# A change to a kernel

A Trainium2 kernel in raw Bass. Each change is traced through the code before it is run; then its result is given, and at the end why.

## The inputs

From the reference program:

~~~python
D_MODEL = 1024
BATCH = 1
SEQ = 2048
DEPTH = 1
DEC_BATCH = 8
DEC_SEQ = 4
PAST_LEN = 2048
PAGE_SIZE = 128
CHUNK = 128
A_GROUPS = 4
A_WIDTH = D_MODEL // 2
A_GROUP_DIM = A_WIDTH // A_GROUPS
HEAD_DIM = 64
B_HEADS = (D_MODEL // 2) // HEAD_DIM
B_KV_HEADS = 2
B_GROUP = B_HEADS // B_KV_HEADS
WINDOW = 128
ROPE_THETA = 10000.0
N_BRANCH = 2
N_GROUPS = 4
EXPERTS_PER_GROUP = 8
N_EXPERTS = N_GROUPS * EXPERTS_PER_GROUP
TOP_K = 2
EXPERT_HIDDEN = D_MODEL // 4
MOE_BLOCK = 128
EPS = 1e-6
Q_WIDTH = B_HEADS * HEAD_DIM
KV_WIDTH = B_KV_HEADS * HEAD_DIM
PROJ_SPLITS = [A_WIDTH, 2 * A_WIDTH, 2 * A_WIDTH + Q_WIDTH, 2 * A_WIDTH + Q_WIDTH + KV_WIDTH, 2 * A_WIDTH + Q_WIDTH + 2 * KV_WIDTH]
PROJ_COLS = 2 * A_WIDTH + Q_WIDTH + 2 * KV_WIDTH + N_BRANCH * D_MODEL
kernel_name = "gated_parallel_chunkmlp_swa_hmoe_step"
_drawn_inputs = setup_inputs
def setup_inputs(seed: int = 0) -> dict:
    key = jax.random.key(seed)
    ks = jax.random.split(key, 32)
    f32 = jnp.float32
    def nrm(k, shape, scale=1.0):
        return jax.random.normal(k, shape, f32) * scale
    L = DEPTH
    D = D_MODEL
    cw = min(WINDOW, PAST_LEN)
    return {
        'x_prompt': nrm(ks[0], (BATCH, SEQ, D)),
        'x_sample': nrm(ks[1], (DEC_BATCH, DEC_SEQ, D)),
        'cache_k': nrm(ks[2], (L, DEC_BATCH, cw, B_KV_HEADS, HEAD_DIM)),
        'cache_v': nrm(ks[3], (L, DEC_BATCH, cw, B_KV_HEADS, HEAD_DIM)),
        'c_prompt': nrm(ks[4], (BATCH, D)),
        'c_sample': nrm(ks[5], (DEC_BATCH, D)),
        'w_ada': nrm(ks[6], (L, D, 6 * D), 0.5 * D ** -0.5),
        'b_ada': nrm(ks[7], (L, 6 * D), 0.02),
        'norm1_g': 1.0 + nrm(ks[8], (L, D), 0.02),
        'w_in': nrm(ks[9], (L, D, PROJ_COLS), D ** -0.5),
        'ln_v_g': 1.0 + nrm(ks[10], (L, A_WIDTH), 0.02),
        'ln_v_b': nrm(ks[11], (L, A_WIDTH), 0.02),
        'w_s': nrm(ks[12], (L, A_GROUPS, CHUNK, CHUNK), CHUNK ** -0.5),
        'b_s': 1.0 + nrm(ks[13], (L, A_GROUPS, CHUNK), 0.02),
        'attn_sinks': nrm(ks[14], (L, B_HEADS), 0.5),
        'w_pa': nrm(ks[15], (L, A_WIDTH, D), A_WIDTH ** -0.5),
        'w_pb': nrm(ks[16], (L, Q_WIDTH, D), Q_WIDTH ** -0.5),
        'w_o': nrm(ks[17], (L, D, D), D ** -0.5),
        'norm2_g': 1.0 + nrm(ks[18], (L, D), 0.02),
        'w_rg': nrm(ks[19], (L, D, N_GROUPS), D ** -0.5),
        'b_rg': nrm(ks[20], (L, N_GROUPS), 0.01),
        'w_re': nrm(ks[21], (L, D, N_EXPERTS), D ** -0.5),
        'b_re': nrm(ks[22], (L, N_EXPERTS), 0.01),
        'w_gate': nrm(ks[23], (L, N_EXPERTS, D, EXPERT_HIDDEN), D ** -0.5),
        'w_up': nrm(ks[24], (L, N_EXPERTS, D, EXPERT_HIDDEN), D ** -0.5),
        'w_down': nrm(ks[25], (L, N_EXPERTS, EXPERT_HIDDEN, D), EXPERT_HIDDEN ** -0.5),
        'normf_g': 1.0 + nrm(ks[26], (D,), 0.02),
    }
def setup_inputs(seed=0):
    import zlib
    import numpy as np
    out = dict(_drawn_inputs(seed))
    spreads = {}
    factors = {'cache_k': 2.884,
     'norm1_g': 2.69,
     'ln_v_g': 2.686,
     'ln_v_b': 2.755,
     'b_s': 8.0,
     'attn_sinks': 63.882,
     'norm2_g': 5.338,
     'b_rg': 8.0,
     'b_re': 8.0,
     'normf_g': 7.669}
    for name, (base, spread) in spreads.items():
        noise = np.random.default_rng([zlib.crc32(name.encode()), seed]).standard_normal(out[name].shape)
        drawn = base * np.exp(spread * noise) if base else spread * noise
        out[name] = __import__('jax').numpy.asarray(drawn.astype(out[name].dtype))
    for name, factor in factors.items():
        out[name] = (out[name] * factor).astype(out[name].dtype)
    return out
~~~

## The kernel

This version passes the check below. Parts that the changes do not touch are left out, as marked.

~~~python
from contextlib import ExitStack
import numpy as np
import concourse.bass as bass
from concourse import mybir
F32 = mybir.dt.float32
F32R = mybir.dt.float32r
I32 = mybir.dt.int32
U32 = mybir.dt.uint32
ALU = mybir.AluOpType
ACT = mybir.ActivationFunctionType
AX_X = mybir.AxisListType.X
P = 128
D = 1024
KD = D // P
SEQ = 2048
PAST = 2048
DEC_B, DEC_T = 8, 4
MS = DEC_B * DEC_T
NT = SEQ // P
TOKENS = SEQ + MS
AW = 512
GROUPS_A = 4
HD = 64
NH = 8
NKV = 2
NC = NH // NKV
# ... lines 27 to 30 left out
HALF = HD // 2
EPS = 1e-6
MIX_COLS = 2 * AW + NH * HD + 2 * NKV * HD
GATE_A, GATE_B = MIX_COLS, MIX_COLS + D
MASKED = -1.0e30
# ... lines 36 to 41 left out
class Count:
    def __init__(self, tile, per):
        self.base, self.n, self.per = tile * per, 0, per
    def next(self):
        self.n += 1
        assert self.n <= self.per
        return self.base + self.n
    def all(self):
        assert self.n == self.per
def constants():
    inv = np.power(10000.0, -2.0 * np.arange(HALF) / HD).astype(np.float32)
    pos = np.concatenate([np.arange(SEQ), np.tile(PAST + np.arange(DEC_T), DEC_B)]).astype(np.float32)
# ... lines 54 to 63 left out
    t = (np.arange(P) % DEC_T)[:, None]
    mask_s = np.full((P, P + DEC_T), MASKED, np.float32)
    mask_s[:, :P][k >= t] = 0.0
    mask_s[:, P:][np.arange(DEC_T)[None, :] <= t] = 0.0
# ... lines 68 to 73 left out
    return {"rope": rope, "mask": mask.reshape(P, 4 * P), "mask_s": mask_s, "small": small, "before": tri,
            "ident": np.eye(P, dtype=np.float32)}
def program(nc, a, outs):
    stack = ExitStack()
    with stack:
        def dram(name, shape, dt=F32):
            return nc.dram_tensor(name, shape, dt).ap()
        s = {
            "ada": dram("ada_rows", (1 + DEC_B, 6 * D)),
# ... lines 83 to 91 left out
        kept = {
            "counts": stack.enter_context(nc.sbuf_tensor("expert_counts", [P, NE], F32)),
            "ident": stack.enter_context(nc.sbuf_tensor("identity", [P, P], F32)),
            "c_t": stack.enter_context(nc.sbuf_tensor("silu_c_T", [P, KD, 1 + DEC_B], F32)),
# ... lines 96 to 118 left out
def condition(nc, a, s, kept, wa):
    CH = 256
    NCH = 2 * D // CH
    assert NCH == KD and (SHIFT1, SCALE1) == (0, 1)
    BUFS = 4
    with ExitStack() as ctx:
        sb, sem = tools(nc, ctx)
        ps = banks(nc, ctx, "cond")
        R = 1 + DEC_B
# ... lines 128 to 131 left out
        rows = sb("ada_sums", [R, 2 * D])
# ... lines 133 to 141 left out
        def _(sp):
# ... lines 143 to 145 left out
            for n in range(NCH):
                if n == BUFS:
                    sp.dma_start(rows[:, :], a["b_ada"][0:1, 0:2 * D].to_broadcast([R, 2 * D])).then_inc(b_in, 16)
                    sp.dma_start(gains[:, :], a["norm1_g"][0:1, :].to_broadcast([R, D])).then_inc(b_in, 16)
# ... lines 150 to 154 left out
            sp.dma_start(s["ada"][:, 0:2 * D], rows[:, :]).then_inc(stored, 16)
# ... lines 156 to 170 left out
        def _(dve):
# ... lines 172 to 178 left out
            for n in range(NCH):
# ... lines 180 to 183 left out
                at = slice(n * CH, (n + 1) * CH)
                nc.vector.tensor_tensor(rows[:, at], ps[1 + n % 2][0:R, 0:CH], rows[:, at], ALU.add).then_inc(row_ready, 1)
            dve.wait_ge(row_ready, NCH)
            part = rows[:, SCALE1 * D:(SCALE1 + 1) * D]
# ... lines 188 to 211 left out
def sweep_mixers(nc, a, s, kept, wa, outs):
    k_prompt, v_prompt, k_sample, v_sample, chunk_v = outs[2:]
    with ExitStack() as ctx:
        sb, sem = tools(nc, ctx)
        ps = banks(nc, ctx, "mix")
# ... lines 217 to 223 left out
        t1 = sb("rope_cos_part", [P, AW])
        t2 = sb("rope_sin_part", [P, AW])
        qr = sb("q_rotated", [P, NC, NKV, HD])
        kr = sb("k_rotated", [P, NKV * HD])
        qT = sb("qT", [P, NC, P])
        kT = sb("kT_prev_cur", [P, 2, P])
        vv = sb("v_prev_cur_next", [P, 3, NKV * HD])
# ... lines 231 to 236 left out
        rope = sb("rope_rows", [P, 2 * HD])
        mask = sb("masks", [P, 2, 2 * P])
        mask_s = sb("mask_sample", [P, P + DEC_T])
        ws = sb("w_s_rows", [P, GROUPS_A, P])
        wsT = sb("w_s_T", [P, GROUPS_A, P])
        ws_s = sb("w_s_sample_rows", [MS, GROUPS_A, MS])
        wsT_s = sb("w_s_sample_T", [MS, GROUPS_A, MS])
        bs = sb("b_s_cols", [P, GROUPS_A])
        bs_s = sb("b_s_sample", [MS, GROUPS_A])
        sink = sb("sink_rows", [P, NH])
        sink_s = sb("sink_sample", [P, NKV])
        tiny = sb("tiny", [P, 64])
        stats = sb("ln_stats", [P, 8])
        half = sb("minus_half", [P, 1])
        sq = sb("squares", [P, D])
        x_in, rope_in, const_in, mod_in = sem("x_in"), sem("rope_in"), sem("const_in"), sem("mod_in")
        sample_in = sem("sample_consts_in")
        d_front, d_back, d_norm = sem("dve_front_steps"), sem("dve_back_steps"), sem("dve_norm_steps")
        mean_sq, var_eps, half_ready = sem("mean_sq"), sem("var_eps"), sem("half_ready")
        k_moved, v_moved = sem("k_moved"), sem("v_moved")
        sumsq, rrms, h_ready = sem("sumsq"), sem("rrms"), sem("h_ready")
        h_turned, hi_ready, lo_ready = sem("h_turned"), sem("h_hi_ready"), sem("h_lo_ready")
        q_done, kv_done, v_done, u_done = sem("q_proj"), sem("kv_proj"), sem("v_proj"), sem("u_proj")
        q_parts, k_parts, qk_rot = sem("q_parts"), sem("k_parts"), sem("qk_rotated")
        vb_ready, v_gelu, u_gelu = sem("vb_ready"), sem("v_gelu"), sem("u_gelu")
        ln_ready, lnr_in, lnr = sem("v_n_ready"), sem("ln_var"), sem("ln_rstd")
        qk_turned, qT_ready, kT_ready = sem("qk_turned"), sem("qT_ready"), sem("kT_ready")
        scored, masked, maxed, probs = sem("scored"), sem("masked"), sem("maxed"), sem("probs")
        p_turned, pT_a, pT_d = sem("probs_turned"), sem("pT_act"), sem("pT_dve")
        weighed, pv_done, obT_hi, obT_lo = sem("probs_weighed"), sem("pv"), sem("obT_hi"), sem("obT_lo")
        mixed, oa_ready, oa_turned, oaT_hi, oaT_lo = (sem("mixed"), sem("out_a"), sem("oa_turned"), sem("oaT_hi"), sem("oaT_lo"))
        stored_h, stored_oa, stored_ob, stored_kv = sem("stored_h"), sem("stored_oa"), sem("stored_ob"), sem("stored_kv")
        ws_zeroed, ws_ready, ws_turned, wsT_ready = sem("w_s_zeroed"), sem("w_s_ready"), sem("w_s_turned"), sem("w_s_T_ready")
        cache_in, vnew_in = sem("cache_in"), sem("v_new_in")
        smp_turned, smp_scored, smp_dve, smp_max, smp_out = [sem(f"sample_{n}") for n in ("turned", "pe", "dve", "max", "out")]
        passed = sem("waits_passed")
        block = ctx.enter_context(nc.Block())
        S = NT
        def tok(ap, i, m):
            return ap[bass.ds(i * P, m), :] if not isinstance(i, int) else ap[i * P:i * P + m, :]
# ... lines 277 to 284 stand in the diff
        v_new = pT[0:DEC_T, 4:12, :]
        @block.sync
        def _(sp):
            sp.dma_start(x[:, :], a["x_prompt"][0, 0:P, :]).then_inc(x_in, 16)
            sp.dma_start(mod[:, 0, :], s["ada"][0:1, SCALE1 * D:(SCALE1 + 1) * D].to_broadcast([P, D])).then_inc(mod_in, 16)
            sp.dma_start(mod[:, 1, :], s["ada"][0:1, SHIFT1 * D:(SHIFT1 + 1) * D].to_broadcast([P, D])).then_inc(mod_in, 16)
            sp.dma_start(rope[:, :], a["rope"][0:P, :]).then_inc(rope_in, 16)
            sp.dma_start(ws[:, :, :], a["w_s"][0].rearrange("g i j -> i g j")).then_inc(const_in, 16)
            sp.dma_start(ln[:, 0, :], a["ln_v_g"][0:1, :].to_broadcast([P, AW])).then_inc(const_in, 16)
            sp.dma_start(ln[:, 1, :], a["ln_v_b"][0:1, :].to_broadcast([P, AW])).then_inc(const_in, 16)
            sp.dma_start(mask[:, :, :], a["mask"].rearrange("p (n k) -> p n k", n=2)).then_inc(const_in, 16)
            sp.dma_start(sink[:, :], a["attn_sinks"][0:1, :].to_broadcast([P, NH])).then_inc(const_in, 16)
            with nc.allow_non_contiguous_dma(reason="a few small transposed vectors, once"):
                sp.dma_start(bs[:, :], a["b_s"][0].rearrange("g i -> i g")).then_inc(const_in, 16)
            def sample_constants():
                sp.wait_ge(ws_zeroed, 1)
                for b in range(DEC_B):
                    at = slice(b * DEC_T, (b + 1) * DEC_T)
                    sp.dma_start(ws_s[at, :, at], a["w_s"][0, :, 0:DEC_T, 0:DEC_T].rearrange("g i j -> i g j")).then_inc(cache_in, 16)
                for n, part in enumerate((SCALE1, SHIFT1)):
                    sp.dma_start(mod_s[:, n, :], s["ada"][1:1 + DEC_B, part * D:(part + 1) * D].unsqueeze(1)
                                 .to_broadcast([DEC_B, DEC_T, D])).then_inc(sample_in, 16)
                sp.dma_start(mask_s[:, :], a["mask_s"]).then_inc(sample_in, 16)
                with nc.allow_non_contiguous_dma(reason="a few small transposed vectors, once"):
                    for g in range(GROUPS_A):
# ... lines 310 to 319 stand in the diff
                for n in range(2):
                    dst = s["hT"][bass.ds(i, 1), :, n * D:(n + 1) * D] if not isinstance(i, int) else s["hT"][i:i + 1, :, n * D:(n + 1) * D]
                    sp.dma_start(dst.rearrange("o p (k m) -> p (o k) m", m=P)[:, :, 0:m], hT[n][:, :, 0:m].bitcast(F32)).then_inc(stored_h, 16)
            def rows_b(i):
                sp.wait_ge(obT_lo, i + 1)
                dst = s["oT"][bass.ds(i, 1), 1, :, :] if not isinstance(i, int) else s["oT"][i:i + 1, 1, :, :]
                sp.dma_start(dst.rearrange("o p c -> p (o c)"), obT[:, :, :].rearrange("p n c -> p (n c)").bitcast(F32)).then_inc(stored_ob, 16)
            def rows_a(i, m):
                sp.wait_ge(oaT_lo, i + 1)
                dst = s["oT"][bass.ds(i, 1), 0, :, :] if not isinstance(i, int) else s["oT"][i:i + 1, 0, :, :]
                if m == P:
                    sp.dma_start(dst.rearrange("o p c -> p (o c)"), oaT[:, :, :].rearrange("p n c -> p (n c)").bitcast(F32)).then_inc(stored_oa, 16)
                else:
                    sp.dma_start(dst.rearrange("o p (c m) -> p (o c) m", m=P)[:, :, 0:m],
                                 oaT[:, :, :].rearrange("p n (k m) -> p (n k) m", m=P)[:, :, 0:m].bitcast(F32)).then_inc(stored_oa, 16)
            def ahead(i):
                sp.wait_ge(h_turned, i)
                sp.dma_start(x[:, :], tok(a["x_prompt"][0], i, P)).then_inc(x_in, 16)
            def angles(i, m):
                sp.wait_ge(k_parts, i)
                sp.dma_start(rope[0:m, :], tok(a["rope"], i, m)).then_inc(rope_in, 16)
# ... lines 341 to 357 left out
            for t, src in ((ck, "cache_k"), (cv, "cache_v")):
                sp.dma_start(t, a[src][0].rearrange("b r g d -> r b (g d)")).then_inc(cache_in, 16)
            stores(NT - 1, P)
            rows_a(NT - 2, P)
            angles(S, MS)
            sp.wait_ge(qk_rot, NT)
# ... lines 364 to 367 left out
            stores(S, MS)
            rows_a(NT - 1, P)
            rows_b(NT - 1)
            sp.wait_ge(qk_rot, S + 1)
            sp.wait_ge(vb_ready, S + 1)
# ... lines 373 to 376 left out
            sp.dma_start(v_new, v_sample[0].rearrange("b t g d -> t b (g d)")).then_inc(vnew_in, 16)
            sp.wait_ge(ln_ready, S + 1)
            sp.dma_start(chunk_v[0].rearrange("b t w -> (b t) w"), v[0:MS, :]).then_inc(stored_kv, 16)
            rows_a(S, MS)
            sp.wait_ge(obT_lo, S + 1)
            sp.dma_start(s["oT"][S, 1].rearrange("p (c m) -> p c m", m=P)[:, :, 0:MS],
# ... lines 383 to 388 left out
        def _(pool):
            pool.memset(half[:, :], -0.5).then_inc(half_ready, 1)
            pool.memset(ws_s[:, :, :], 0.0).then_inc(ws_zeroed, 1)
            pool.memset(kT[:, 0, :], 0.0).then_inc(ws_zeroed, 1)
            pool.memset(vv[:, 0:2, :], 0.0).then_inc(ws_zeroed, 1)
            pool.wait_ge(half_ready, 1)
            def rms_root(i, m):
# ... lines 396 to 398 left out
                pool.tensor_tensor(tiny[0:m, 2:3], tiny[0:m, 1:2], half[0:m, :], ALU.pow).then_inc(rrms, 1)
            def ln_root(i, m):
# ... lines 401 to 403 left out
                pool.tensor_tensor(tiny[0:m, 4:5], tiny[0:m, 3:4], half[0:m, :], ALU.pow).then_inc(lnr, 1)
# ... lines 405 to 408 left out
            pool.affine_select(out=ws[:, :, :], in_=ws[:, :, :], compare_op=ALU.is_ge, fill=0.0, base=0,
                               pattern=[[0, GROUPS_A], [-1, P]], channel_multiplier=1).then_inc(ws_ready, 1)
            pool.wait_ge(cache_in, 16 * DEC_B)
            pool.affine_select(out=ws_s[:, :, :], in_=ws_s[:, :, :], compare_op=ALU.is_ge, fill=0.0, base=0,
                               pattern=[[0, GROUPS_A], [-1, MS]], channel_multiplier=1).then_inc(ws_ready, 1)
# ... lines 414 to 417 left out
            rms_root(S, MS)
            ln_root(NT - 1, P)
            ln_root(S, MS)
        @block.scalar
        def _(act):
# ... lines 423 to 434 left out
            def keep_k(i):
                act.wait_ge(scored, i + 1)
                nc.scalar.copy(kT[:, 0, :], kT[:, 1, :]).then_inc(k_moved, 1)
# ... lines 438 to 461 left out
            def turned(i, m, first):
                act.wait_ge(qk_turned, i + 1)
                nc.scalar.copy(qT[:, :, 0:m], ps[0][:, :].rearrange("p (k m) -> p k m", m=P)[:, :, 0:m]).then_inc(qT_ready, 1)
                if not first:
                    act.wait_ge(k_moved, i)
                nc.scalar.copy(kT[:, 1, 0:m], ps[1][:, 0:m]).then_inc(kT_ready, 1)
# ... lines 468 to 478 left out
            def softmax(i):
                for h in range(NH):
                    act.wait_ge(maxed, i * 2 + 1 + h // 4)
                    last = nc.scalar.activation(sc[:, h, :], sc[:, h, :], ACT.Exp, scale=HD ** -0.5,
# ... lines 483 to 511 left out
            square(S, MS)
            tile(NT - 1, m_next=MS)
            act.wait_ge(stored_kv, 32)
            values(S, MS, False)
            gelu_v(S, MS)
            back_probs(NT - 1)
            turned(S, MS, False)
            back_out(NT - 1)
            gelu_u(S, MS, False)
            out_a(S, MS, False)
            act.wait_ge(smp_max, 1)
            for j in range(2):
                nc.scalar.activation(s_rows[:, j, :], s_rows[:, j, :], ACT.Exp, scale=HD ** -0.5,
# ... lines 525 to 530 left out
        def _(dve):
# ... lines 532 to 544 left out
            def rotary(i, m, src, heads, done):
                w = heads * HD
                r3 = lambda t: t[0:m, 0:w].rearrange("p (h d) -> p h d", d=HD)
                co = rope[0:m, 0:HD].unsqueeze(1).to_broadcast([m, heads, HD])
                si = rope[0:m, HD:HD + HALF].unsqueeze(1).to_broadcast([m, heads, HALF])
                so = rope[0:m, HD + HALF:2 * HD].unsqueeze(1).to_broadcast([m, heads, HALF])
                nc.vector.tensor_tensor(r3(t1), r3(src), co, ALU.mult)
                nc.vector.tensor_tensor(r3(t2)[:, :, 0:HALF], r3(src)[:, :, HALF:HD], si, ALU.mult)
                nc.vector.tensor_tensor(r3(t2)[:, :, HALF:HD], r3(src)[:, :, 0:HALF], so, ALU.mult).then_inc(done, 1)
                dve.wait_ge(done, i + 1)
            def queries(i, m):
# ... lines 556 to 559 left out
                nc.vector.tensor_tensor(qr[0:m, :, :, :].rearrange("p c g d -> p g c d"),
                                        t1[0:m, :].rearrange("p (g c d) -> p g c d", g=NKV, c=NC),
                                        t2[0:m, :].rearrange("p (g c d) -> p g c d", g=NKV, c=NC), ALU.add).then_inc(d_front, 1)
                return c
            def keys(i, m, c):
                dve.wait_ge(d_front, c.next())
                dve.wait_ge(vb_ready, i + 1)
                rotary(i, m, ps[2], NKV, k_parts)
                nc.vector.tensor_tensor(kr[0:m, :], t1[0:m, 0:128], t2[0:m, 0:128], ALU.add).then_inc(qk_rot, 1)
# ... lines 569 to 583 left out
            def out_a(i, m, b):
                dve.wait_ge(mixed, i + 1)
                dve.wait_ge(u_gelu, i + 1)
                for g in range(GROUPS_A):
                    at = slice(g * P, (g + 1) * P)
# ... lines 589 to 596 left out
            def softmax(i, mask_i, half):
                c = Count(i, 8)
                c.n = 3 * half
                heads = slice(4 * half, 4 * half + 4)
                at = lambda base: tiny[:, base + 4 * half:base + 4 * half + 4]
                if half == 0:
                    dve.wait_ge(scored, i + 1)
                for n in (2 * half, 2 * half + 1):
                    last = nc.vector.tensor_tensor(sc[:, 2 * n:2 * n + 2, :], ps[4 + n][:, :].rearrange("p (h k) -> p h k", h=2),
                                                   mask_i.unsqueeze(1).to_broadcast([P, 2, 2 * P]), ALU.add)
                last.then_inc(masked, 1)
                dve.wait_ge(masked, i * 2 + half + 1)
                nc.vector.tensor_reduce(at(8), sc[:, heads, :], AX_X, ALU.max).then_inc(d_back, 1)
                dve.wait_ge(d_back, c.next())
                nc.vector.scalar_tensor_tensor(out=at(8), in0=at(8), scalar=HD ** -0.5, in1=sink[:, heads],
# ... lines 612 to 616 left out
            def sums(i):
# ... lines 618 to 625 left out
                nc.vector.tensor_tensor(sc[:, :, :], sc[:, :, :], tiny[:, 48:56].unsqueeze(2).to_broadcast([P, NH, 2 * P]),
# ... lines 627 to 631 left out
                last.then_inc(pT_d, 1)
            def low_b(i):
                dve.wait_ge(obT_hi, i + 1)
                nc.vector.tensor_tensor(obT[:, 1, :], ps[4][:, :], obT[:, 0, :].bitcast(F32), ALU.subtract).then_inc(obT_lo, 1)
            def tile(i, mask_i, first=False, m_next=P, g_next=mod):
                c = queries(i, P)
                if not first:
                    sums(i - 1)
                keys(i, P, c)
                norm_v(i, P, c, None if first else lambda: back_probs(i - 1))
                norm(i + 1, m_next, g_next)
                if not first:
                    low_b(i - 1)
                out_a(i, P, bs)
                low(i + 1, m_next)
                softmax(i, mask_i, 0)
                low_a(i, P)
                softmax(i, mask_i, 1)
            dve.wait_ge(mod_in, 32)
            norm(0, P, mod)
            low(0, P)
            dve.wait_ge(const_in, 16 * 6)
# ... lines 654 to 703 stand in the diff
            view = lambda t: t.rearrange("p (k m) -> p k m", m=P)[:, :, 0:MS]
            nc.vector.tensor_tensor(view(obT[:, 1, :]), obT_f, view(obT[:, 0, :]).bitcast(F32), ALU.subtract).then_inc(obT_lo, 1)
        @block.tensor
        def _(pe):
            ident = kept["ident"]
            def turn(out, src, m=P):
                return nc.tensor.transpose(out, src, ident[0:m, 0:m])
            def turn_h(i, m, first=False):
                pe.wait_ge(h_ready, i + 1)
                if not first:
                    pe.wait_ge(qT_ready, i)
                    pe.wait_ge(kT_ready, i)
                for k in range(KD):
                    last = turn(ps[k // 4][:, (k % 4) * P:(k % 4) * P + m], x[0:m, k * P:(k + 1) * P], m)
                last.then_inc(h_turned, 1)
            def project(bank, at, n, m, ks=range(KD)):
                for k in ks:
                    last = three(nc.tensor, ps[bank][0:m, 0:n], (hT[0][:, k, 0:m], hT[1][:, k, 0:m]),
                                 (wa[0][:, k, at:at + n], wa[1][:, k, at:at + n]), k == 0, k == KD - 1)
                return last
            def tile(i, m, first=False):
                pe.wait_ge(hi_ready, i + 1)
# ... lines 726 to 734 left out
                if not first:
                    pe.wait_ge(weighed, i)
                    for h in range(NH):
                        for j in range(2):
                            t = 2 * h + j
                            last = turn(ps[4 + t // 4][:, (t % 4) * P:(t % 4 + 1) * P], sc[:, h, j * P:(j + 1) * P])
                    last.then_inc(p_turned, 1)
                pe.wait_ge(qk_rot, i + 1)
                for c in range(NC):
                    turn(ps[0][:, c * P:c * P + m], qr[0:m, c, :, :].rearrange("p g d -> p (g d)"), m)
                turn(ps[1][:, 0:m], kr[0:m, :], m).then_inc(qk_turned, 1)
                if first:
                    pe.wait_ge(ws_ready, 2)
                    for g in range(GROUPS_A):
                        turn(ps[6][:, g * P:(g + 1) * P], ws[:, g, :])
                    for g in range(GROUPS_A):
                        last = turn(ps[7][0:MS, g * MS:(g + 1) * MS], ws_s[:, g, :], MS)
                    last.then_inc(ws_turned, 1)
                pe.wait_ge(k_parts, i + 1)
                pe.wait_ge(vb_ready, i + 1)
                project(2, 0, 512, m, range(0, 4))
                if not first:
                    pe.wait_ge(pT_a, i)
                    pe.wait_ge(pT_d, i)
                    pe.wait_ge(v_moved, i * 2)
                    for j in range(2):
                        for g in range(NKV):
                            heads = pT[:, 2 * NC * g:2 * NC * (g + 1), :].rearrange("p (h j) q -> p h j q", j=2)[:, :, j, :]
                            last = nc.tensor.matmul(ps[4][g * HD:(g + 1) * HD, :].rearrange("p (h q) -> p h q", h=NC),
# ... lines 764 to 769 stand in the diff
                for g in range(GROUPS_A):
# ... lines 771 to 776 stand in the diff
                if not first:
                    pe.wait_ge(obT_lo, i)
                for h in (0, 4, 1, 5, 2, 6, 3, 7):
                    g, c = h // NC, h % NC
                    last = nc.tensor.matmul(ps[4 + h // 2][:, (h % 2) * 2 * P:(h % 2 + 1) * 2 * P],
                                            qT[g * HD:(g + 1) * HD, c, :],
                                            kT[g * HD:(g + 1) * HD, :, :].rearrange("p j k -> p (j k)"), start=True, stop=True)
                last.then_inc(scored, 1)
            def turn_a(i, m):
                pe.wait_ge(oa_ready, i + 1)
                for k in range(4):
                    last = turn(ps[2][:, k * P:k * P + m], oa[0:m, k * P:(k + 1) * P], m)
                last.then_inc(oa_turned, 1)
            turn_h(0, P, True)
            tile(0, P, True)
            turn_h(1, P)
            scores(0, True)
            turn_a(0, P)
            with pe.Fori(1, NT - 1) as i:
                tile(i, P)
                turn_h(i + 1, P)
                scores(i, False)
                turn_a(i, P)
            tile(NT - 1, P)
            turn_h(S, MS)
            scores(NT - 1, False)
# ... lines 803 to 846 stand in the diff
def gate_a(nc, a, s, kept, sem, ps, weights, shared):
    with ExitStack() as ctx:
        sb = lambda name, shape, dt=F32: ctx.enter_context(nc.sbuf_tensor(name, shape, dt))
        w, raw, raw_in, raw_hi, raw_lo = weights
        KW = KD + 8
        assert KW == 2 * KD
        hb = sb("h_parts", [P, 2, 2 * D], F32R)
        ob = sb("mixer_parts", [P, 2, 2, 2 * AW], F32R)
        R = 1 + DEC_B
        PARTS = (GATE1, SHIFT2, SCALE2, GATE2)
        wc = [sb(f"w_ada_part{n}", [P, 4, 512]) for n in range(2)]
        sums = sb("ada_late", [P, D])
        gain = sb("norm2_late", [P, D])
        ma = sb("ma_rows", [P, 2, D])
        pb = sb("pb_rows", [P, 2, D])
        tg = sb("tanh_rows", [P, D])
        c_now = [sb(f"c_now{n}", [P, R]) for n in range(2)]
        first_h, tile_in = sem("ga_first_h"), (sem("ga_tile_in0"), sem("ga_tile_in1"))
        gated, pa_done, pb_done = sem("ga_gate"), sem("ga_pa"), sem("ga_pb")
        tanhed, ma_ready, pb_ready = sem("ga_tanh"), sem("ga_ma"), sem("ga_pb_rows")
        stored_ma, stored_pb = (sem("ga_st_ma0"), sem("ga_st_ma1")), (sem("ga_st_pb0"), sem("ga_st_pb1"))
# ... lines 868 to 870 left out
        shared.update(gated=gated, pa_done=pa_done, pb_done=pb_done, tanhed=tanhed, ma_ready=ma_ready, pb_ready=pb_ready,
                      stored_ma=stored_ma, stored_pb=stored_pb, ada_rows=ada_rows, ada_stored=ada_stored)
# ... lines 873 to 877 left out
        def on_sync(sp):
            def load_h(i, par, m, done=None):
                src = s["hT"][bass.ds(i, 1), :, :].rearrange("o p c -> p (o c)")
                sp.dma_start(view(hb[:, par, :], m, 16).bitcast(F32), view(src, m, 16)).then_inc(done or tile_in[par], 16)
            def load_o(i, par, m):
                for n in range(2):
                    src = s["oT"][bass.ds(i, 1), n, :, :].rearrange("o p c -> p (o c)")
                    sp.dma_start(view(ob[:, par, n, :], m, 8).bitcast(F32), view(src, m, 8)).then_inc(tile_in[par], 16)
# ... lines 886 to 889 left out
            def load_ada(k, half, done=None):
                if done is not None:
                    sp.wait_ge(ada_done, done)
                src = a["w_ada"][0, bass.ds(k * P, P), PARTS[0] * D:].rearrange("p (a c) -> p a c", a=4)
                sp.dma_start(wc[half][:, :, :], src[:, :, half * 512:(half + 1) * 512]).then_inc(wc_in[half], 16)
            for k, src in enumerate(slices()):
                if k >= 8:
                    sp.wait_ge(raw_hi, k - 7)
                sp.dma_start(raw(k), src).then_inc(raw_in[k % 8], 16)
# ... lines 899 to 902 left out
            for c in range(NC):
                k = KD + 4 + c
                sp.wait_ge(raw_hi, k - 7)
                for g in range(NKV):
                    h = g * NC + c
                    sp.dma_start(raw(k)[g * HD:(g + 1) * HD], a["w_pb"][0, h * HD:(h + 1) * HD, :]).then_inc(raw_in[k % 8], 16)
# ... lines 909 to 912 left out
            for j, part in enumerate(PARTS):
                sp.dma_start(sums[32 * j:32 * j + R, :], a["b_ada"][0:1, part * D:(part + 1) * D].to_broadcast([R, D])).then_inc(bias_in, 16)
            scale2 = slice(32 * PARTS.index(SCALE2), 32 * PARTS.index(SCALE2) + R)
            sp.dma_start(gain[scale2, :], a["norm2_g"][0:1, :].to_broadcast([R, D])).then_inc(bias_in, 16)
# ... lines 917 to 963 left out
        def on_vector(dve):
# ... lines 965 to 967 left out
            def condition(i, k, half, before):
                if before is not None:
                    wait_apart(dve, ada_done, before, passed)
                nc.vector.tensor_copy(c_now[half][:, :], kept["c_t"][:, bass.ds(k, 1), :].rearrange("p o r -> p (o r)")).then_inc(c_ready, 1)
            def tile(i, par, m, second):
# ... lines 973 to 976 left out
                for n in range(2):
                    at = slice(n * 512, (n + 1) * 512)
# ... lines 979 to 990 left out
            for half in range(2):
                dve.wait_ge(ada_done, NT - 1 + half)
                at = slice(half * 512, (half + 1) * 512)
                for j in range(4):
                    rows = slice(32 * j, 32 * j + R)
                    nc.vector.tensor_tensor(sums[rows, at], ps[6 + half][rows, :], sums[rows, at], ALU.add).then_inc(ada_rows, 1)
            dve.wait_ge(ada_rows, 8)
            rows = slice(32 * PARTS.index(SCALE2), 32 * PARTS.index(SCALE2) + R)
            nc.vector.scalar_tensor_tensor(out=sums[rows, :], in0=sums[rows, :], scalar=1.0, in1=gain[rows, :],
                                           op0=ALU.add, op1=ALU.mult).then_inc(ada_scaled, 1)
            tile(NT, 0, MS, 16 * NT // 2)
        def on_tensor(pe):
# ... lines 1003 to 1026 left out
            def condition(i, half, landed, first=False, last=False):
                pe.wait_ge(wc_in[half], landed)
                pe.wait_ge(c_ready, i + 1)
                for j in range(4):
                    done = nc.tensor.matmul(ps[6 + half][32 * j:32 * j + R, :], c_now[half][:, :], wc[half][:, j, :],
                                            start=first, stop=last, tile_position=(0, 32 * j))
# ... lines 1033 to 1046 left out
def gate_b(nc, a, s, kept, sem, ps, weights, shared, small, ready, early):
    with ExitStack() as ctx:
# ... lines 1049 to 1065 left out
        before = sb("before", [P, P])
        ones = sb("ones", [P, P])
        half = kept["half"]
        FILL = 3 * TABLE // (2 * P)
        assert 3 * TABLE % (2 * P) == 0 and FILL % 3 == 0 and FILL <= D
# ... lines 1071 to 1097 left out
        def on_sync(sp):
            def slice_in(k):
# ... lines 1100 to 1107 left out
                src = a["w_in"][0, k * P:(k + 1) * P, GATE_B:GATE_B + D] if k < KD else a["w_o"][0, (k - KD) * P:(k - KD + 1) * P, :]
                sp.dma_start(raw(k), src).then_inc(raw_in[k % 8], 16)
            def load_h(i, m, first=False):
                if not first:
                    sp.wait_ge(gated, i)
                src = s["hT"][bass.ds(i, 1), :, :].rearrange("o p c -> p (o c)")
                sp.dma_start(view(hb[:, :], m, 16).bitcast(F32), view(src, m, 16)).then_inc(h_in, 16)
# ... lines 1115 to 1119 left out
            def load_x(i, m, first=False):
# ... lines 1121 to 1123 left out
                src = a["x_prompt"][0, bass.ds(i * P, P), :] if m == P else a["x_sample"].rearrange("b t d -> (b t) d")
                sp.dma_start(x[0:m, :], src).then_inc(x_in, 16)
# ... lines 1126 to 1142 left out
            for n, part in enumerate((GATE1, SCALE2, SHIFT2)):
                cols = slice(part * D, (part + 1) * D)
                sp.dma_start(mods[:, n, :], s["ada"][0:1, cols].to_broadcast([P, D])).then_inc(const_in, 16)
                sp.dma_start(mods_s[:, n, :], s["ada"][1:1 + DEC_B, cols].unsqueeze(1).to_broadcast([DEC_B, DEC_T, D])).then_inc(const_in, 16)
# ... lines 1147 to 1161 left out
        def on_gpsimd(pool):
            pool.wait_ge(shared["ada_stored"], 64)
            pool.memset(half[:, :], -0.5).then_inc(setup, 1)
# ... lines 1165 to 1171 left out
            pool.dma_start(rb[:, 0:N_GROUPS], a["b_rg"][0:1, :].to_broadcast([P, N_GROUPS])).then_inc(tables_in, 16)
            pool.dma_start(rb[:, N_GROUPS:], a["b_re"][0:1, :].to_broadcast([P, NE])).then_inc(tables_in, 16)
# ... lines 1174 to 1180 left out
            def rms(i, m):
# ... lines 1182 to 1184 left out
                pool.tensor_tensor(tb[0:m, 2:3], tb[0:m, 1:2], half[0:m, :], ALU.pow).then_inc(root, 1)
# ... lines 1186 to 1251 left out
        def on_vector(dve):
# ... lines 1253 to 1272 left out
            def split(i, m):
                dve.wait_ge(mT_hi, i + 1)
                for n in range(2):
                    at = slice(n * 512, (n + 1) * 512)
                    last = nc.vector.tensor_tensor(view(mT[1][:, at], m, 4), view(ps[2 + n][:, :], m, 4), view(mT[0][:, at], m, 4).bitcast(F32), ALU.subtract)
                last.then_inc(mT_lo, 1)
            def residual(i, m, g):
                dve.wait_ge(o_done, i + 1)
                dve.wait_ge(x_in, i * 16 + 16)
                for n in range(2):
                    at = slice(n * 512, (n + 1) * 512)
# ... lines 1284 to 1293 left out
            def route(i, m):
# ... lines 1295 to 1310 left out
                step(nc.vector.tensor_tensor(r[0:m, 64:96].rearrange("p (g e) -> p g e", g=N_GROUPS), le.rearrange("p (g e) -> p g e", g=N_GROUPS),
                                             oh.unsqueeze(2).to_broadcast([m, N_GROUPS, PER_GROUP]), ALU.mult))
# ... lines 1313 to 1319 left out
                step(nc.vector.scalar_tensor_tensor(out=r[0:m, 114:116], in0=r[0:m, 38:39].to_broadcast([m, 2]), scalar=float(PER_GROUP),
# ... lines 1321 to 1332 left out
            def rank(i, m):
# ... lines 1334 to 1348 left out
                step(nc.vector.tensor_copy(rec[0:m, :, 0], idf[0:m, :].to_broadcast([m, 2])))
                step(nc.vector.scalar_tensor_tensor(out=rec[0:m, :, 1], in0=idf[0:m, :].to_broadcast([m, 2]), scalar=2.0,
# ... lines 1351 to 1380 left out
        def on_tensor(pe):
# ... lines 1382 to 1396 left out
            def turn(i, m, src, bank, done):
                for k in range(KD):
                    last = nc.tensor.transpose(ps[bank + k // 4][:, (k % 4) * P:(k % 4) * P + m], src[0:m, k * P:(k + 1) * P], ident[0:m, 0:m])
                last.then_inc(done, 1)
            def turn_m(i, m):
# ... lines 1402 to 1404 left out
                turn(i, m, mb, 2, m_turned)
# ... lines 1406 to 1411 left out
            def turn_h2(i, m):
# ... lines 1413 to 1415 left out
                turn(i, m, h2, 4, h2_turned)
# ... lines 1417 to 1519 left out
def experts(nc, a, s, kept, sb, sem, ps, ring, downs, listing, ready, outs):
# ... lines 1521 to 1541 left out
    NB, NX = 4, 8
# ... lines 1543 to 1548 left out
    t, minus_half = ready["rms"], kept["half"]
    def pairs(sp, i, m):
        src = s["y2"][i * 2 * P:i * 2 * P + 2 * m, :].rearrange("(t k) d -> t k d", k=2)
        sp.dma_start(pair[i % NB][0:m], src).then_inc(g_in[i % NB], 16)
# ... lines 1553 to 1557 left out
    LAST = 4
    TOTAL, REST = 3, 4
    half = lambda slot: 1 if slot == LAST else slot % 2
# ... lines 1561 to 1566 left out
        at = field * P + b
        ap = lists[0:1, at:at + 1] if isinstance(at, int) else lists[0:1, bass.ds(at, 1)]
        return eng.value_load(ap, min_val=(0, 1, 0)[field], max_val=(RING - 1, NE, TABLE - P)[field])
    def on_sync(sp):
# ... lines 1571 to 1587 left out
        assert RING == 4
# ... lines 1589 to 1613 left out
        for n, e in ((0, NE - 4), (1, NE - 2)):
# ... lines 1615 to 1618 left out
            if n == 0:
                wait_apart(sp, w_lo, last_block(NE - 3) * 2, passed)
                sp.dma_start(gates[0], s["ada"][0:1, GATE2 * D:].to_broadcast([P, D])).then_inc(gates_in, 16)
                sp.dma_start(gates[1][0:MS, :], s["ada"][1:1 + DEC_B, GATE2 * D:].unsqueeze(1)
                             .to_broadcast([DEC_B, DEC_T, D])).then_inc(gates_in, 16)
                sp.dma_start(gates[2], a["normf_g"].unsqueeze(0).to_broadcast([P, D])).then_inc(gates_in, 16)
# ... lines 1625 to 1642 left out
    def on_gpsimd(pool):
# ... lines 1644 to 1653 left out
        def scatter(b, slot):
            wait_apart(pool, y_out, b + 1, passed)
            pool.indirect_dma_start(out=s["y2"], out_offset=bass.IndirectOffsetOnAxis(ap=rec[:, slot, 0:1].bitcast(U32), axis=0),
                                    in_=y[:, half(slot), :], in_offset=None,
                                    bounds_check=2 * TOKENS - 1, oob_is_err=False).then_inc(stored[half(slot)], 16)
# ... lines 1659 to 1687 left out
    def on_scalar(act):
# ... lines 1689 to 1718 left out
        def weigh(b, slot, landed, before):
            act.wait_ge(down, b + 1)
            if before is not None:
                act.wait_ge(stored[half(slot)], before)
            act.wait_ge(rec_in[slot], landed)
            for n in range(2):
                last = nc.scalar.activation(y[:, half(slot), n * 512:(n + 1) * 512], ps[5 + n][:, :], ACT.Copy, scale=weight(slot))
# ... lines 1726 to 1784 left out
    def on_vector(dve):
# ... lines 1786 to 1791 left out
        def weights(b, par):
            slot = listed(dve, 0, b)
            for n in range(2):
                at = slice(n * HG, (n + 1) * HG)
# ... lines 1796 to 1808 left out
        for n in range(2):
            at = slice(n * HG, (n + 1) * HG)
# ... lines 1811 to 1823 left out
        def add(i, m):
            k, rows = i % NB, gate if i < NT else gate_s
            dve.wait_ge(paired, i + 1)
            for h in range(2):
                at = slice(h * 512, (h + 1) * 512)
                last = nc.vector.tensor_tensor(pair[k][0:m, 0, at], ps[2 * k + h][0:m, :], rows[0:m, at], ALU.mult)
# ... lines 1830 to 1845 left out
    def on_tensor(pe):
        ident = kept["ident"]
        pe.wait_ge(ready["lists"], 1)
        def turn(b, par, n):
            pe.wait_ge(x_in[par], n * 16 + 16)
            if not isinstance(b, int) or b > 0:
                pe.wait_ge(xT_lo, b)
            for k in range(KD):
                last = nc.tensor.transpose(ps[k // 4][:, (k % 4) * P:(k % 4 + 1) * P], xg[:, par, k * P:(k + 1) * P], ident[:, :])
            last.then_inc(x_turned, 1)
        def gate_up(b, par):
# ... lines 1857 to 1860 left out
            for k in range(KD):
                at = slice(k * 2 * EH, (k + 1) * 2 * EH)
# ... lines 1863 to 1883 left out
        def step(b, par, n):
            turn_h(b - 1, 1 - par)
            gate_up(b, par)
            turn(b + 1, 1 - par, n)
            out(b - 1, 1 - par)
        turn(0, 0, 0)
        gate_up(0, 0)
        turn(1, 1, 0)
# ... lines 1892 to 1919 left out
def finish(nc, a, s, kept, outs):
    with ExitStack() as ctx:
        sb, sem = tools(nc, ctx)
        ps = banks(nc, ctx, "fin")
        small = sb("small", [P, 48])
        kept["half"] = sb("minus_half_row", [P, 1])
# ... lines 1926 to 1981 left out
_OUTS = [(1, SEQ, D), (DEC_B, DEC_T, D), (1, 1, WIN, NKV, HD), (1, 1, WIN, NKV, HD), (1, DEC_B, DEC_T, NKV, HD),
         (1, DEC_B, DEC_T, NKV, HD), (1, DEC_B, DEC_T, AW)]
# ... lines 1984 to 1996 left out
~~~

## The check

Each version is built for the chip and then run in the instruction-level simulator with its race detector on. The run must end, and the outputs must be finite and agree with the reference within bounds. A version can fail by a data race, a semaphore race, a deadlock, NaN or inf, wrong values, a read of memory that it has not written, or a refusal by the build. The simulator fills memory that was never written with NaN and refuses most reads of bytes that still belong to an earlier tile.

## Change 1, to the kernel above

~~~diff
--- before.py
+++ after.py
@@ -277,8 +277,9 @@
         ck = mod[:, 0, :].rearrange("p (b d) -> p b d", b=DEC_B)
         cv = mod[:, 1, :].rearrange("p (b d) -> p b d", b=DEC_B)
         ckT = x[:, :].rearrange("p (b r) -> p b r", b=DEC_B)
-        sT = t1[:, 0:256]
-        sT2 = t2[0:DEC_T, 0:256]
+        HQ = NKV * NC * DEC_T
+        q_apart = t1[:, 0:DEC_B * HQ].rearrange("p (b r) -> p b r", b=DEC_B)
+        assert 4 * HQ == P and DEC_B == 8
         s_rows = sc[:, 0:2, 0:P + DEC_T]
         pT_s = pT[:, 0:2, :].rearrange("p a b -> p (a b)")
         pT2_s = pT[0:DEC_T, 2:4, :].rearrange("p a b -> p (a b)")
@@ -310,10 +311,12 @@
                         sp.dma_start(bs_s[:, g:g + 1], a["b_s"][0, g:g + 1, 0:DEC_T].unsqueeze(2)
                                      .to_broadcast([DEC_B, DEC_T, 1])).then_inc(sample_in, 16)
                     by_head = a["attn_sinks"].rearrange("o (h x) -> (o h) x", x=1)
-                    for b in range(DEC_B):
+                    for b in range(4):
                         for g in range(NKV):
-                            sp.dma_start(sink_s[b * 16:(b + 1) * 16, g:g + 1],
-                                         by_head[g * NC:(g + 1) * NC, :].unsqueeze(1).to_broadcast([NC, DEC_T, 1])).then_inc(sample_in, 16)
+                            at = b * HQ + g * NC * DEC_T
+                            for j in range(2):
+                                sp.dma_start(sink_s[at:at + NC * DEC_T, j:j + 1],
+                                             by_head[g * NC:(g + 1) * NC, :].unsqueeze(1).to_broadcast([NC, DEC_T, 1])).then_inc(sample_in, 16)
             def stores(i, m):
                 sp.wait_ge(lo_ready, i + 1)
                 sp.wait_ge(hi_ready, i + 1)
@@ -654,50 +657,50 @@
             tile(0, mask[:, 0, :], first=True)
             with dve.Fori(1, NT - 1) as i:
                 tile(i, mask[:, 1, :])
-            dve.wait_ge(sample_in, 16 * (3 + GROUPS_A + DEC_B * NKV))
+            dve.wait_ge(sample_in, 16 * (3 + GROUPS_A + 4 * NKV * 2))
             tile(NT - 1, mask[:, 1, :], m_next=MS, g_next=mod_s)
             c = queries(S, MS)
             sums(NT - 1)
             dve.wait_ge(stored_kv, 32)
             keys(S, MS, c)
+            nc.vector.memset(q_apart, 0.0).then_inc(smp_dve, 1)
             norm_v(S, MS, c, lambda: back_probs(NT - 1))
             low_b(NT - 1)
+            dve.wait_ge(smp_dve, 1)
+            dve.wait_ge(qT_ready, S + 1)
+            for g in range(NKV):
+                half = slice(g * HD, (g + 1) * HD)
+                own = q_apart[half, :, g * NC * DEC_T:(g + 1) * NC * DEC_T].rearrange("p b (c t) -> p c b t", c=NC)
+                nc.vector.tensor_copy(own, qT[half, :, 0:MS].rearrange("p c (b t) -> p c b t", b=DEC_B)).then_inc(smp_dve, 1)
+            for n in range(2):
+                dve.wait_ge(smp_turned, n + 1)
+                nc.vector.tensor_copy(ckT[:, 4 * n:4 * n + 4, :], ps[6 + n][:, :].rearrange("p (b r) -> p b r", b=4)).then_inc(smp_dve, 1)
             out_a(S, MS, bs_s)
             low_a(S, MS)
-            for n in range(2):
-                dve.wait_ge(smp_turned, n + 1)
-                last = nc.vector.tensor_copy(ckT[:, 4 * n:4 * n + 4, :], ps[6 + n][:, :].rearrange("p (b r) -> p b r", b=4)).then_inc(smp_dve, 1)
             dve.wait_ge(smp_scored, 1)
-            for g in range(NKV):
-                nc.vector.tensor_copy(sT[:, g * P:(g + 1) * P], ps[4 + g][:, 0:P])
-                last = nc.vector.tensor_copy(sT2[:, g * P:(g + 1) * P], ps[6 + g][0:DEC_T, 0:P])
-            last.then_inc(smp_dve, 2)
-            dve.wait_ge(smp_scored, 2)
-            nc.vector.tensor_tensor(s_rows[:, :, 0:P], ps[6][:, 0:2 * P].rearrange("p (j k) -> p j k", j=2),
-                                    mask_s[:, 0:P].unsqueeze(1).to_broadcast([P, 2, P]), ALU.add).then_inc(smp_dve, 1)
-            nc.vector.tensor_tensor(s_rows[:, :, P:P + DEC_T], ps[7][:, 0:2 * DEC_T].rearrange("p (j k) -> p j k", j=2),
-                                    mask_s[:, P:P + DEC_T].unsqueeze(1).to_broadcast([P, 2, DEC_T]), ALU.add).then_inc(smp_dve, 1)
-            dve.wait_ge(smp_dve, 6)
+            for j in range(2):
+                nc.vector.tensor_tensor(s_rows[:, j, :], ps[4 + j][:, 0:P + DEC_T], mask_s[:, :], ALU.add).then_inc(smp_dve, 1)
+            dve.wait_ge(smp_dve, 7)
             nc.vector.tensor_reduce(tiny[:, 8:10], s_rows, AX_X, ALU.max).then_inc(smp_dve, 1)
-            dve.wait_ge(smp_dve, 7)
+            dve.wait_ge(smp_dve, 8)
             nc.vector.scalar_tensor_tensor(out=tiny[:, 8:10], in0=tiny[:, 8:10], scalar=HD ** -0.5, in1=sink_s[:, :],
                                            op0=ALU.mult, op1=ALU.max).then_inc(smp_dve, 1)
-            dve.wait_ge(smp_dve, 8)
+            dve.wait_ge(smp_dve, 9)
             nc.vector.tensor_scalar(tiny[:, 16:18], tiny[:, 8:10], -1.0, None, ALU.mult).then_inc(smp_dve, 1)
-            dve.wait_ge(smp_dve, 9)
+            dve.wait_ge(smp_dve, 10)
             nc.vector.tensor_tensor(tiny[:, 24:26], tiny[:, 16:18], sink_s[:, :], ALU.add).then_inc(smp_max, 1)
             dve.wait_ge(probs, S + 1)
             nc.vector.tensor_tensor(tiny[:, 32:34], tiny[:, 32:34], tiny[:, 40:42], ALU.add).then_inc(smp_dve, 1)
-            dve.wait_ge(smp_dve, 10)
+            dve.wait_ge(smp_dve, 11)
             nc.vector.reciprocal(tiny[:, 48:50], tiny[:, 32:34]).then_inc(smp_dve, 1)
-            dve.wait_ge(smp_dve, 11)
+            dve.wait_ge(smp_dve, 12)
             nc.vector.tensor_tensor(s_rows, s_rows, tiny[:, 48:50].unsqueeze(2).to_broadcast([P, 2, P + DEC_T]), ALU.mult).then_inc(smp_dve, 1)
-            dve.wait_ge(smp_scored, 3)
+            dve.wait_ge(smp_scored, 2)
             nc.vector.tensor_copy(pT_s, ps[4][:, 0:256]).then_inc(smp_dve, 1)
             nc.vector.tensor_copy(pT2_s, ps[5][0:DEC_T, 0:256]).then_inc(smp_dve, 1)
-            dve.wait_ge(smp_scored, 4)
+            dve.wait_ge(smp_scored, 3)
             for g in range(NKV):
-                src = ps[6][0:HD, g * P:(g + 1) * P].rearrange("p (b c t) -> p c b t", b=DEC_B, c=NC)
+                src = ps[6][g * HD:(g + 1) * HD, 0:DEC_B * HQ].rearrange("p (b g c t) -> p g c b t", b=DEC_B, g=NKV, c=NC)[:, g]
                 last = nc.vector.tensor_copy(obT_f[g * HD:(g + 1) * HD, :, :].rearrange("p c (b t) -> p c b t", t=DEC_T), src)
             last.then_inc(smp_out, 1)
             dve.wait_ge(obT_hi, S + 1)
@@ -764,6 +767,8 @@
                                                     vv[:, j, g * HD:(g + 1) * HD], heads, start=(j == 0), stop=(j == 1))
                     last.then_inc(pv_done, 1)
                 project(2, 0, 512, m, range(4, KD)).then_inc(u_done, 1)
+                if m == MS:
+                    turn_cache()
                 pe.wait_ge(ln_ready, i + 1)
                 if first:
                     pe.wait_ge(wsT_ready, 2)
@@ -771,6 +776,12 @@
                     w = wsT[:, g, :] if m == P else wsT_s[:, g, :]
                     last = nc.tensor.matmul(ps[3][0:m, g * P:(g + 1) * P], w, v[0:m, g * P:(g + 1) * P], start=True, stop=True)
                 last.then_inc(mixed, 1)
+            def turn_cache():
+                pe.wait_ge(cache_in, 16 * (DEC_B + 2))
+                for n in range(2):
+                    for b in range(4):
+                        last = turn(ps[6 + n][:, b * P:(b + 1) * P], ck[:, 4 * n + b, :])
+                    last.then_inc(smp_turned, 1)
             def scores(i, first):
                 pe.wait_ge(qT_ready, i + 1)
                 pe.wait_ge(kT_ready, i + 1)
@@ -803,44 +814,27 @@
             turn_a(NT - 1, P)
             tile(S, MS)
             turn_a(S, MS)
-            pe.wait_ge(cache_in, 16 * (DEC_B + 2))
-            for n in range(2):
-                if n == 0:
-                    pe.wait_ge(obT_lo, NT)
-                for b in range(4):
-                    last = turn(ps[6 + n][:, b * P:(b + 1) * P], ck[:, 4 * n + b, :])
-                last.then_inc(smp_turned, 1)
-            pe.wait_ge(smp_dve, 2)
-            pe.wait_ge(qT_ready, S + 1)
+            pe.wait_ge(smp_dve, 5)
             pe.wait_ge(kT_ready, S + 1)
+            pe.wait_ge(obT_lo, NT)
             for b in range(DEC_B):
-                for g in range(NKV):
-                    at = slice(g * P + b * 16, g * P + (b + 1) * 16)
-                    rows = slice(g * HD, (g + 1) * HD)
-                    q = qT[rows, :, b * DEC_T:(b + 1) * DEC_T]
-                    own = slice(b * 16, (b + 1) * 16)
-                    nc.tensor.matmul(ps[4 + g][:, own].rearrange("p (c t) -> p c t", t=DEC_T), ckT[rows, b, :], q, start=True, stop=True)
-                    last = nc.tensor.matmul(ps[6 + g][0:DEC_T, own].rearrange("p (c t) -> p c t", t=DEC_T),
-                                            kT[rows, 1, b * DEC_T:(b + 1) * DEC_T], q, start=True, stop=True)
+                rows = slice(b % 4 * HQ, (b % 4 + 1) * HQ)
+                nc.tensor.matmul(ps[4 + b // 4][rows, 0:P], q_apart[:, b, :], ckT[:, b, :], start=True, stop=True,
+                                 tile_position=(0, b % 4 * HQ))
+                last = nc.tensor.matmul(ps[4 + b // 4][rows, P:P + DEC_T], q_apart[:, b, :], kT[:, 1, b * DEC_T:(b + 1) * DEC_T],
+                                        start=True, stop=True, tile_position=(0, b % 4 * HQ))
             last.then_inc(smp_scored, 1)
-            pe.wait_ge(smp_dve, 4)
-            for j in range(2):
-                turn(ps[6][:, j * P:(j + 1) * P], sT[:, j * P:(j + 1) * P])
-                last = turn(ps[7][:, j * DEC_T:(j + 1) * DEC_T], sT2[:, j * P:(j + 1) * P], DEC_T)
-            last.then_inc(smp_scored, 1)
-            pe.wait_ge(smp_dve, 12)
+            pe.wait_ge(smp_dve, 13)
             for j in range(2):
                 turn(ps[4][:, j * P:(j + 1) * P], s_rows[:, j, 0:P])
                 last = turn(ps[5][0:DEC_T, j * P:(j + 1) * P], s_rows[:, j, P:P + DEC_T])
             last.then_inc(smp_scored, 1)
-            pe.wait_ge(smp_dve, 14)
+            pe.wait_ge(smp_dve, 15)
             pe.wait_ge(vnew_in, 16)
             for b in range(DEC_B):
-                for g in range(NKV):
-                    at = slice(g * P + b * 16, g * P + (b + 1) * 16)
-                    cols = slice(g * HD, (g + 1) * HD)
-                    nc.tensor.matmul(ps[6][0:HD, at], cv[:, b, cols], pT_s[:, at], start=True, stop=False)
-                    last = nc.tensor.matmul(ps[6][0:HD, at], v_new[:, b, cols], pT2_s[:, at], start=False, stop=True)
+                at = slice(b * HQ, (b + 1) * HQ)
+                nc.tensor.matmul(ps[6][:, at], cv[:, b, :], pT_s[:, at], start=True, stop=False)
+                last = nc.tensor.matmul(ps[6][:, at], v_new[:, b, :], pT2_s[:, at], start=False, stop=True)
             last.then_inc(smp_scored, 1)
 def view(t, m, n):
     return t.rearrange("p (k m) -> p k m", m=P)[:, 0:n, 0:m]
~~~

### Trace

1. Hunks in order.
- Views: `sT`, `sT2` go. `q_apart` = `t1[:, 0:256]` seen as [128, 8, 32], with `HQ` = 2*4*4 = 32.
- Sync: `sink_s` is filled by 4*2*2 DMAs on `sample_in`.
- Vector: a memset of `q_apart`, two query copies, earlier `ckT` copies, two adds from `ps[4]`/`ps[5]`, new `smp_dve` numbers, a new output gather from `ps[6]`.
- Tensor: `turn_cache()` inside `tile(S, MS)` writes `ps[6]`, `ps[7]`. Scores go to column tiles of `ps[4]`, `ps[5]`. The second transpose round is gone. The value matmuls are 128 rows wide.

2. Sink counts. `sample_in` gets 2 (`mod_s`) + 1 (`mask_s`) + 4 (`bs_s`) + 16 = 23 increments of 16. The wait is 16*(3+4+16) = 368 = 16*23. Rows: b=0,g=0 gives 0:16; b=0,g=1 gives 16:32; b=3,g=1 gives 112:128. All 128 rows of both columns are written.

3. Row meaning. Score row p = 32*(b%4) + 16g + 4c + t in bank 4 + b//4. The sink source for (g, c) is `by_head[g*NC + c]` repeated over t, which fits both j. `mask_s` depends on p % 4 = t, so one mask serves both j.

4. `smp_dve`: memset 1, query copies 2 and 3, `ckT` copies 4 and 5, adds 6 and 7, reduce 8, max 9, negate 10, sum 11, reciprocal 12, multiply 13, `pT_s` 14, `pT2_s` 15. Waits: 1 before the copies, PE 5, then 7, 8, 9, 10, 11, 12, PE 13, PE 15. Each matches its producer, and all increments come from one engine in order. `smp_scored` is 1 scores, 2 transposes, 3 values; the waits are 1, 2, 3.

5. Are the query copies right? `own` takes [64, 8, 16] and becomes [64, 4, 8, 4]; the source `qT[half, :, 0:MS]` becomes [64, 4, 8, 4]. Both are F32, starting at partition 0 or 64. Writer of `qT`: ACT, covered by `dve.wait_ge(qT_ready, S + 1)`. The memset covers all 256 columns on 128 partitions, so the other half is zero and not stale. `dve.wait_ge(smp_dve, 1)` puts memset before copy.

6. Does the memset collide with `keys(S, MS, c)`? Its last operation reads `t1[0:m, 0:128]` into `kr` and increments `qk_rot`; the memset follows with no wait on `qk_rot`. It is a write after a read on one in-order queue. The Trainium skill's VectorE page measures a same-engine read after write as stale; it gives no stale case for the reverse. Here reader and writer both advance from column 0, one column per cycle or slower, and the writer is issued later. The passing code does place waits at similar spots: `dve.wait_ge(d_front, c.next())` ahead of the `rotary` in `keys`, and `act.wait_ge(k_moved, i)` before ACT rewrites `kT[:, 1]`. Those waits hint that the detector might want one here, but prove nothing. This remains a residual risk.

7. Does another user of `t1` fall between the memset and the score matmuls? `norm_v`, `back_probs`, `out_a` and `low_a` run there. Their deciding lines are left out. The printed calls show no `t1` argument.

8. `turn_cache()` and its banks. Former reads of `ps[6]`/`ps[7]` are the probability copies of tile 15. In `tile(16, MS)` PE waits `pT_a >= 16` and `pT_d >= 16` before the value matmuls, which touch only `ps[4]`; `turn_cache` follows. The removed `obT_lo` wait protected `ps[4]`, and it now stands before the score matmuls. While PE writes `ps[7]`, DVE may read `ps[6]`: two banks.

9. Source of the transposes: `ck` in `mod[:, 0, :]`, with `cache_in` at 16*(8+2) = 160 = eight `ws_s` pieces plus `ck`, `cv`. The full total is required, so no partial DMA can satisfy it. SP issues those loads before `stores(NT - 1, P)`, and thus without needing tile S.

10. `ckT` lies in `x`. Its last PE reader is `turn_h(S, MS)`, earlier in PE order; matmuls complete in program order by the TensorE page. DVE waits `smp_turned` 1 and 2, which come later on PE, so that read is over.

11. Can the new order hang? PE: `turn_cache` needs only `cache_in`, then waits `ln_ready` 17, produced in `norm_v(S)` before DVE waits on `smp_turned`. DVE: `low_b(15)` needs ACT `back_out(15)`, which follows `turned(S)`; `qT_ready` 17 comes from that `turned`. Then `smp_turned`, then `out_a` needs `mixed`, which PE issues after `turn_cache`. No cycle.

12. Scores. For b=0: output `ps[4][0:32, 0:128]`, stationary `q_apart[:, 0, :]` [128, 32], moving [128, 128]; position (0, 0). For b=3: rows 96:128, position (0, 96). For b=7: `ps[5][96:128]`. New keys go to columns 128:132 from `kT[:, 1, 4b:4b+4]`. The output start matches the column tile, as the TensorE page demands, and row tile 0 is common to all. The second `start=True` in a quadrant clears bits, not data, and neither group accumulates later. 132 columns fit a 512-column bank.

13. Former readers of `ps[4]`: `obT_lo >= 16` covers DVE, and `low_b` had waited `obT_hi`, covering ACT. `ps[5]`: `pT_d`. `kT_ready` 17 is waited.

14. Adds write `sc[:, 0:2, 0:132]` after `smp_scored` 1. PE's reads of `sc` for tile 15 precede those matmuls on its queue. Each add has one PSUM input.

15. Values. Probability row p of j lands in `pT_s` column j*128 + p = 32b + 16g + 4c + t, so `at` = 32b:32b+32 is right. Output `ps[6][:, at]` is [128, 32]; `start` then `stop` are adjacent per b, so no open group is cleared. `ps[6]` was last read by the `ckT` copy, below `smp_dve` 15. The gather selects rows of g and columns of g: [64, 4, 8, 4] into the matching `obT_f` view. Cross-g products stay unread.

16. Names. `half = slice(...)` is local to the vector function; the printed `softmax` has its own parameter of that name, and the -0.5 tensor is used on gpsimd. `turn_cache` is defined before the first `tile` call. `m == MS` is a Python test, true only for S.

17. Weighing: counts, layout, banks and queue order all close. The riskiest new access is the memset of `t1` behind the `kr` add, closed only by DVE issuing in order with the reader ahead; a data race there would be met first if it is judged unordered. The likelier forecast is a pass.

Verdict before the run: it passes the check (chance of passing: 66 in 100).

### Result

The version failed with a data race.

~~~text
RaceCondition: Single-core race (core 0)
WRITE(rope_cos_part) without proper synchronization with prior op READ(rope_cos_part) which is DVE instruction #668, but this WRITE is only synchronized with DVE instructions through #667.
Prior Instruction I-1049 : DVE TensorTensor wait:S[k_parts]>=17 out=[dt.float32@k_rotated_set:[[128, 32], [1, 128]]] in=[dt.float32@rope_cos_part_set:[[512, 32], [1, 128]], dt.float32@rope_sin_part_set:[[512, 32], [1, 128]]] op=AluOpType.add  update:S[qk_rotated]++1
Current Instruction I-1050 : DVE Memset out=[dt.float32@rope_cos_part_set:[[512, 128], [1, 256]]] mode=Const constant=0  update:S[sample_dve]++1
~~~

## Trying a fix

Step 6 named this fault: the `q_apart` memset (I-1050) overwrites `t1`, `rope_cos_part`, which the `kr` add (I-1049, DVE #668) reads. The memset is ordered only through #667. A repair can wait for that add's `qk_rot` increment, number `S + 1`, before the memset.

~~~diff
--- before.py
+++ after.py
@@ -664,4 +664,5 @@
             dve.wait_ge(stored_kv, 32)
             keys(S, MS, c)
+            dve.wait_ge(qk_rot, S + 1)
             nc.vector.memset(q_apart, 0.0).then_inc(smp_dve, 1)
             norm_v(S, MS, c, lambda: back_probs(NT - 1))
~~~

The `kr` add is the only printed increment of `qk_rot`, once per tile, so count 17 marks the end of its read of `t1`. The add is already issued, so the wait cannot deadlock, and no `smp_dve` number moves. The remaining risk is a second fault behind the first: left-out lines that use `t1` after the memset, or the new column-tile matmuls. The printed counts close, so a pass is likelier. Chance of passing: 84 in 100.

The patched version passed the check.

The run confirms that the wait removes the reported race and that no second fault hid behind it; the patched version was not run on a chip. The patch cures the fault and keeps the whole change. Moving the memset below `dve.wait_ge(qT_ready, S + 1)`, with `dve.wait_ge(smp_dve, 1)` moved behind the memset, is another place, not run, since that count is reached through `qk_rot`.

## Why change 1 failed

Issue order on the Vector engine does not order a write behind an earlier read for this check; a semaphore wait or an explicit drain must. The first half of the rule comes from the message. Before the change, `t1` was reused as `sT` after `dve.wait_ge(smp_scored, 1)`, an increment that PE reaches after its own `pe.wait_ge(qk_rot, i + 1)`.

Harm on a chip is unclear. The write trails the read from column 0, so harm looks unlikely, but this was not run.

The trace in hindsight. Step 6 found the exact pair and the missing wait, and then left it as "a residual risk". Step 17 called it closed "only by DVE issuing in order". That assumed that queue order satisfies the detector, from a skill page measurement that covers only the opposite hazard.

The printed code argued against the assumption. Step 6 quoted two waits, `dve.wait_ge(d_front, c.next())` in `keys` and `act.wait_ge(k_moved, i)` in `turned`, and said that they "prove nothing". Each stands on one engine between a read of a buffer and a rewrite of it: `t1` in the first case, likely so as the count rests on left-out lines, and `kT[:, 1]` in the second.

The trace never listed the protection that the old reuse of `t1` had when `sT` was removed.

To carry over. When an added write on the Vector engine reuses a scratch buffer after an operation on the same engine that reads it, look for a wait between them that covers the reader: on its own increment, or on one that is reached only after it, as `smp_scored` was for `sT`. Here the race detector does not accept Vector queue order for a write after a read.
